# A change to a kernel

A Trainium2 kernel in Tile. Each change is traced through the code before it is run; then its result is given, and at the end why.

## The inputs

From the reference program:

~~~python
D_MODEL = 1024
BATCH = 1
SEQ = 512
DEPTH = 2
GRID_W = 64
CTX_LEN = 256
N_MIXERS = 2
N_MLA = (DEPTH + 1) // 2
N_HYENA = DEPTH // 2
MLA_HEADS = 16
QK_NOPE = 64
QK_ROPE = 32
QK_DIM = QK_NOPE + QK_ROPE
V_HEAD = 64
Q_LORA = 512
KV_LORA = 256
ROPE_THETA = 10000.0
Q_BLOCK = 128
HY_BANDS = 16
HY_POS_DIM = 1 + 2 * HY_BANDS
HY_FILTER_HIDDEN = 64
HY_DECAY_SLOW = math.log(100.0) / 1.5
HY_DECAY_FAST = math.log(100.0) / 0.3
HY_FILTER_INIT = 0.02
D_FF = 2816
EPS = 1e-6
F32 = jnp.float32
DEPTH_2 = 1
SSM_WIDTH = D_MODEL // 2
SSM_GROUP_SIZE = 16
SSM_GROUPS = SSM_WIDTH // SSM_GROUP_SIZE
SSM_STATE = 64
DT_MIN = 1e-3
DT_MAX = 1e-1
POOL_WIDTH = D_MODEL // 2
POOL_WINDOWS = (2, 4, 8, 16)
POOL_GROUPS = len(POOL_WINDOWS)
POOL_GROUP = POOL_WIDTH // POOL_GROUPS
N_IN = 2 * SSM_WIDTH + 2 * POOL_WIDTH + 2 * D_MODEL
_drawn_inputs = setup_inputs
def setup_inputs(seed=0):
    out = dict(first_inputs(seed))
    for name, value in second_inputs(seed + 1).items():
        if name != "x":
            out[name + "_2"] = value
    return out
def setup_inputs(seed=0):
    import zlib
    import numpy as np
    out = dict(_drawn_inputs(seed))
    spreads = {}
    factors = {'mla_g_q': 8.0,
     'hy_b_out': 8.0,
     'ffn_conv_b': 2.734,
     'b_in_2': 7.982,
     'ssm_log_dt_2': 45.384,
     'ssm_lam_re_2': 64.0,
     'ssm_lam_im_2': 38.432,
     'ssm_b_re_2': 54.736,
     'ssm_b_im_2': 58.968,
     'ssm_c_re_2': 56.36,
     'ssm_c_im_2': 55.88,
     'ssm_b_glu_2': 54.767}
    for name, (base, spread) in spreads.items():
        noise = np.random.default_rng([zlib.crc32(name.encode()), seed]).standard_normal(out[name].shape)
        drawn = base * np.exp(spread * noise) if base else spread * noise
        out[name] = jnp.asarray(drawn.astype(out[name].dtype))
    for name, factor in factors.items():
        out[name] = (out[name] * factor).astype(out[name].dtype)
    return out
~~~

## The kernel

This version passes the check below. Parts that the changes do not touch are left out, as marked.

~~~python
import math
from contextlib import ExitStack
import numpy as np
import concourse.bass as bass
import concourse.tile as tile
from concourse import mybir
F32 = mybir.dt.float32
F32R = mybir.dt.float32r
AF = mybir.ActivationFunctionType
ALU = mybir.AluOpType
AX = mybir.AxisListType
PSUM = bass.MemoryType.PSUM
DRAM = bass.MemoryType.DRAM
D = 1024
L = 512
LC = 256
KT = 8
H = 16
DFF = 2816
NP = 22
EPS = 1e-6
QK_SCALE = 1.0 / math.sqrt(96)
G = 32
T = 8
NJ = L // T
TWO_PI = 2.0 * math.pi
MAGIC = 12582912.0
# ... lines 28 to 31 left out
HYX = ((), (), (0,1), (2, 3, 4, 5, 6, 7))
VEC = {}
# ... lines 34 to 41 left out
NVEC = _off
def _cols(v):
    return np.asarray(v).reshape(-1, 128).T
# ... lines 45 to 60 left out
    def blocks(w, kt):
        k, n = w.shape
        nm = n // 128
        a = w.reshape(kt, 128, nm, 128).transpose(2, 0, 1, 3).reshape(nm * kt, 128, 128)
        a = a.reshape(nm * kt // 8, 8, 128, 128).transpose(0, 2, 1, 3)
        return a.reshape(nm * kt // 8, 128, 1024)
# ... lines 67 to 90 left out
    order = []
# ... lines 92 to 101 left out
    order = [0, 1, 2, 3] + [b for i in range(4) for b in (8 + i, 12 + i)] + [4, 5, 6, 7]
# ... lines 103 to 110 left out
    def hn(a):
        return a.reshape(2, 16, 64).transpose(0, 2, 1).reshape(128, 16)
# ... lines 113 to 115 left out
    def hb(a):
        return a.reshape(2, 16, 64, 16).transpose(0, 2, 1, 3).reshape(128, 256)
    def hc(a):
        return a.reshape(2, 16, 16, 64).transpose(0, 3, 1, 2).reshape(128, 256)
# ... lines 120 to 162 left out
def build(nc, tc, A, dbg=None):
# ... lines 164 to 166 left out
    def dump(name, ap):
        if name in dbg:
            nc.sync.dma_start(out=dbg[name], in_=ap)
    const = es.enter_context(tc.tile_pool(name="const", bufs=1))
    es_w = ExitStack()
    rawb = 4
    wp = es_w.enter_context(tc.tile_pool(name="wp", bufs=4))
    dram = es.enter_context(tc.tile_pool(name="dram", bufs=1, space=DRAM))
    vecs = const.tile([128, NVEC], F32, name="vecs")
    ident = const.tile([128, 128], F32, name="ident")
    ones = const.tile([128, 128], F32, name="ones")
    epst = const.tile([128, 1], F32, name="epst")
    dummy = const.tile([128, 1], F32, name="dummy")
    mods = const.tile([128, 96], F32, name="mods")
    moda = const.tile([128, 64], F32, name="moda")
    c2 = const.tile([128, 16], F32, name="c2")
# ... lines 183 to 185 left out
    def V(name, i=0, n=1):
        o = VEC[name][0] + i
        return vecs[:, o:o + n]
    def low(n):
        return tc.high_priority(offset=-n)
    def opool(es_, name, bufs, **kw):
        if "space" not in kw:
            kw["reuse_waits"] = "tile"
        return es_.enter_context(tc.tile_pool(name=name, bufs=bufs, **kw))
    class Stream:
        def __init__(self, src, name, width=1024, ahead=1):
            self.src, self.name, self.blk, self.w, self.ahead = src, name, {}, width, ahead
        def load(self, b):
            if b in self.blk or b >= self.src.shape[0]:
                return
            w = self.w
            raw = wp.tile([128, w], F32, name=f"r_{self.name}_{b}", tag="raw", bufs=rawb)
            nc.sync.dma_start(out=raw, in_=self.src[b])
            hi = wp.tile([128, w], F32R, name=f"h_{self.name}_{b}", tag="whi")
            lo = wp.tile([128, w], F32R, name=f"l_{self.name}_{b}", tag="wlo")
            act.activation(hi, raw, AF.Copy)
            dve.tensor_tensor(out=lo, in0=raw, in1=hi.bitcast(F32), op=ALU.subtract)
            self.blk[b] = (hi, lo)
        def block(self, b):
            for i in range(self.ahead + 1):
                self.load(b + i)
            return self.blk[b]
        def unit(self, u):
            hi, lo = self.block(u // 8)
            o = (u % 8) * 128
            return hi[:, o:o + 128], lo[:, o:o + 128]
    def split(dsthi, dstlo, src):
        act.activation(dsthi, src, AF.Copy)
        dve.tensor_tensor(out=dstlo, in0=src, in1=dsthi.bitcast(F32), op=ALU.subtract)
    def mm3(ps, w, a, start, stop):
        pe.matmul(ps, w[0], a[0], start=start, stop=False)
        pe.matmul(ps, w[0], a[1], start=False, stop=False)
        pe.matmul(ps, w[1], a[0], start=False, stop=stop)
    def chunk(ps, ws, u0, acts, sl, hook=None):
        n = len(acts)
        for k in range(n):
            mm3(ps, ws.unit(u0 + k), (acts[k][0][:, sl], acts[k][1][:, sl]), k == 0, k == n - 1)
            if hook is not None:
                next(hook, None)
    FULL = slice(0, L)
    HALVES = (slice(0, 256), slice(256, 512))
    def lead(pss, ws, u0s, acts, mid=None):
        n = len(acts)
        for sl in HALVES:
            for k in range(n):
                if mid is not None and sl is HALVES[0] and k == 3:
                    mid()
                for ps, u0 in zip(pss, u0s):
                    mm3(ps[:, sl], ws.unit(u0 + k), (acts[k][0][:, sl], acts[k][1][:, sl]), k == 0, k == n - 1)
    def affine(tp, t, rs, g, sh, hi, lo):
        w = t.shape[-1]
        y = tp.tile([128, 256], F32, name="ny", tag="ny", bufs=3)[:, :w]
        dve.scalar_tensor_tensor(out=y, in0=t, scalar=g, in1=rs, op0=ALU.mult, op1=ALU.mult)
        if sh is None:
            act.activation(hi, y, AF.Copy)
            return dve.tensor_tensor(out=lo, in0=y, in1=hi.bitcast(F32), op=ALU.subtract)
        else:
            act.activation(hi, y, AF.Identity, bias=sh)
            return dve.scalar_tensor_tensor(out=lo, in0=y, scalar=sh, in1=hi.bitcast(F32), op0=ALU.add, op1=ALU.subtract)
    def pair_tiles(pool, name, n, w=L, tag=None):
        his = [pool.tile([128, w], F32R, name=f"{name}h{k}", tag=tag or f"{name}h{k}") for k in range(n)]
        los = [pool.tile([128, w], F32R, name=f"{name}l{k}", tag=tag or f"{name}l{k}") for k in range(n)]
        return his, los
    def residual_gemm(pp, ws, acts, evac, u_of=lambda m: m * 8, klead=2, nhalf=2, nxt=None, norm=None, at={}):
        if callable(acts):
            n = KT
        else:
            n, acts = len(acts), acts.__getitem__
        def done(m, sl, ps):
            evac(m, sl, ps)
            if norm is not None:
                norm.add(m, sl)
        pss = [pp.tile([128, L], F32, name="ps_r", tag="mm") for _ in range(klead)]
        for k in range(n):
            if k in at:
                at[k]()
            for m in range(klead):
                mm3(pss[m], ws.unit(u_of(m) + k), acts(k), k == 0, k == n - 1)
        acts = [acts(k) for k in range(n)]
        for m in range(klead):
            done(m, FULL, pss[m])
        for m in range(klead, KT - nhalf):
            ps = pp.tile([128, L], F32, name="ps_r", tag="mm")
            chunk(ps, ws, u_of(m), acts, FULL)
            done(m, FULL, ps)
        if not nhalf:
            return
        if nxt is not None:
            for b in range(3):
                nxt.load(b)
        tc.keep_in_program_order(act.activation(dummy, epst, AF.Sqrt))
        for i, sl in enumerate(HALVES):
            for m in range(KT - nhalf, KT):
                ps = pp.tile([128, L], F32, name="ps_r", tag="mm")
                chunk(ps[:, :256], ws, u_of(m), acts, sl)
                if i == 1 and m == KT - nhalf:
                    norm.stat(0)
                done(m, sl, ps[:, :256])
        norm.apply(0)
    def M(l, part, k=0, n=8):
        o = l * 48 + part * 8 + k
        return mods[:, o:o + n]
    gM0, gC0, gF0, gM1, gF1, gb1 = [moda[:, 8 * i:8 * i + 8] for i in range(6)]
    shc = moda[:, 48:56]
    def gain(dst, sc, g):
        dve.scalar_tensor_tensor(out=dst, in0=sc, scalar=1.0, in1=g, op0=ALU.add, op1=ALU.mult)
    def mod_row(mpool, cb, n):
        raw = mpool.tile([128, 1024], F32, name="mr", tag="mr", bufs=2)
        nc.sync.dma_start(out=raw, in_=A["modT"][n - 16])
        dve.tensor_tensor_reduce(raw, raw, cb, 1.0, 0.0, ALU.mult, ALU.add, mods[:, n:n + 1])
    def mod_bias(n0, n1):
        dve.tensor_tensor(out=mods[:, n0:n1], in0=mods[:, n0:n1], in1=V("modb", n0, n1 - n0), op=ALU.add)
    def load_cb(mpool):
        cb = mpool.tile([128, 1024], F32, name="cb")
        nc.sync.dma_start(out=cb, in_=A["crow"].broadcast_to([128, 1024]))
        act.activation(cb, cb, AF.Silu)
        return cb
    act.activation(c2, c2, AF.Silu)
    es_a = ExitStack()
    rp = opool(es_a, "rp", 1, side="right")
    tp = opool(es_a, "tp0", 2, side="right")
    x0 = [rp.tile([128, L], F32, name=f"x0_{k}") for k in range(KT)]
    cts = [rp.tile([128, LC], F32, name=f"ct{k}") for k in range(KT)]
    def again(k, name):
        return rp.tile([128, L], F32, name=name, tag=f"x0_{k}")
    def againc(k, name):
        return rp.tile([128, LC], F32, name=name, tag=f"ct{k}")
    pp = opool(es_a, "pp0", 5, space=PSUM)
    psm = [pp.tile([2, 512], F32, name=f"psm{i}", tag="mm") for i in range(4)]
    def hyena_inputs(hp, t, n1):
        for n, sh, src in (("zT", [33, L], A["zT"]), ("fw1", [33, 64], A["fw1"]), ("fw2", [64, 64], A["fw2"]),
                           ("fv", [64, 4], A["fvec"]), ("fw3", [64, 2048], A["fw3"]), ("nt", [128, 4], A["negt"]),
                           ("db", [1, 1024], A["dbias"]), ("dec", [128, 1024], A["decay"].broadcast_to([128, 1024])))[len(t):n1]:
            t[n] = hp.tile(sh, F32, name=n)
            nc.sync.dma_start(out=t[n], in_=src)
    def range_sin(tp, out, a, shape, quarter=False, tag=""):
        n = tp.tile(shape, F32, name="rsn" + tag, tag="rsn" + tag, bufs=1)
# ... lines 328 to 333 left out
        r = tp.tile(shape, F32, name="rsr" + tag, tag="rsr" + tag, bufs=1)
# ... lines 335 to 341 left out
    Hd = dram.tile([2, 8, 128, 512], F32, name="Hd")
    def hyena_filter(hp, tp, pp, t):
        fv = t["fv"]
        src, wgt = t["zT"], t["fw1"]
        for i in range(2):
            ps = pp.tile([128, L], F32, name="psf", tag="mm")
            pe.matmul(ps[:64], wgt, src, start=True, stop=True)
            a = tp.tile([64, L], F32, name="fa", bufs=1)
            dve.tensor_scalar(out=a, in0=ps[:64], scalar1=fv[:, 2 * i:2 * i + 1], scalar2=fv[:, 2 * i + 1:2 * i + 2],
                              op0=ALU.add, op1=ALU.mult)
            g = hp.tile([64, L], F32, name=f"fg{i}")
# ... lines 353 to 357 left out
        for hf in range(2):
            cs = slice(hf * 512, hf * 512 + 512)
            ps = pp.tile([128, L], F32, name="psr", tag="mm")
            pe.matmul(ps[0:1], src[:, 0:1], fw3[:, cs], start=True, stop=True)
            dve.tensor_tensor(out=db[:, cs], in0=ps[0:1], in1=db[:, cs], op=ALU.add)
        w3a = hp.tile([64, 1024], F32, name="w3a")
# ... lines 364 to 366 left out
        W = 256
        for qd in range(4):
# ... lines 369 to 372 left out
            for r in range(4):
                w = tp.tile([128, W], F32, name="win", bufs=4)
                act.activation(w, dec, AF.Exp, scale=t["nt"][:, r:r + 1])
                win.append(w)
            for ab in range(2):
                th, tl = [], []
                for r in range(4):
                    ps = pp.tile([128, L], F32, name="psh", tag="mm")
                    pe.matmul(ps[:, :W], src[:, r::4], w3[ab][:, cs], start=True, stop=True)
                    a = tp.tile([128, W], F32, name="ta")
# ... lines 383 to 385 left out
                    h_ = tp.tile([128, W], F32R, name="tah", bufs=5)
                    l_ = tp.tile([128, W], F32R, name="tal", bufs=5)
# ... lines 388 to 391 left out
                def acc(ps, terms):
                    for i, (o, r) in enumerate(terms):
                        mm3(ps, tabs[o], (th[r], tl[r]), i == 0, i == len(terms) - 1)
# ... lines 395 to 400 left out
                ):
                    ps = pp.tile([128, 2, W], F32, name="pac", tag="mm")
                    acc(ps[:, 0], ta)
                    acc(ps[:, 1], tb)
                    sb = tp.tile([128, W], F32, name="sb")
                    act.activation(sb, ps[:, 1], AF.Copy)
                    for e in range(2):
                        o = tp.tile([128, W], F32, name="ho", bufs=3)
# ... lines 409 to 421 left out
    def mod_load(n0, n1):
        for n in range(n0, n1):
            mraw[n] = wp.tile([128, 1024], F32, name="rmod", tag="raw")
            nc.sync.dma_start(out=mraw[n], in_=A["mod0"][n])
    def mod_mm(n0, n1):
        for n in range(n0, n1):
            k = n % 8
            for i in range(2):
                pe.matmul(psm[2 * (n // 8) + i], c2[:, 2 * k:2 * k + 2], mraw[n][:, i * 512:(i + 1) * 512],
                          start=(k == 0), stop=(k == 7))
    scc = const.tile([128, 16], F32, name="scc")
    def mod_cols(hf):
        scr = [tp.tile([128, L], F32, name="scr", tag="zf", bufs=3)[0:2] for _ in range(2)]
        act.activation(scr[0], psm[2 * hf], AF.Copy)
        dve.tensor_copy(scr[1], psm[2 * hf + 1])
        pst = pp.tile([128, 16], F32, name="pst0", tag="mm")
        for n in range(8):
            pe.transpose(pst[:, 2 * n:2 * n + 2], scr[n // 4][:, (n % 4) * 128:(n % 4 + 1) * 128], ident[0:2, 0:2])
        pv = pst.rearrange("p (j n s) -> p j s n", j=2, s=2)
# ... lines 441 to 447 left out
    def square_add(acc, t, first):
        if first:
            act.activation(acc, t, AF.Square)
        else:
            sq = tp.tile([128, L], F32, name="sqf", tag="sqf")[:, :t.shape[-1]]
            act.activation(sq, t, AF.Square)
            dve.tensor_tensor(out=acc, in0=acc, in1=sq, op=ALU.add)
    def rstd(tiles, dim):
        w = tiles[0].shape[-1]
        acc = tp.tile([128, L], F32, name="saf", tag="saf", bufs=1)[:, :w]
        for k, t in enumerate(tiles):
            square_add(acc, t, k == 0)
        return rstd_of(acc, dim)
    def rstd_of(acc, dim):
        w = acc.shape[-1]
        ps = pp.tile([128, L], F32, name="ps_st", tag="mm")
        pe.matmul(ps[:, :w], ones, acc, start=True, stop=True)
        rs = tp.tile([128, L], F32, name="rsf", tag="rsf", bufs=1)[:, :w]
        act.activation(rs, ps[:, :w], AF.Sqrt, bias=epst, scale=1.0 / dim)
        dve.reciprocal(out=rs, in_=rs)
        return rs
    def modulate(t, g, sh, hi, lo):
        z = tp.tile([128, L], F32, name="zf", tag="zf", bufs=3)[:, :t.shape[-1]]
        act.activation(z, t, AF.Identity, scale=g, bias=sh)
        split(hi, lo, z)
# ... lines 473 to 476 left out
    hx = list(zip(hh, hl))
    hc = list(zip(ch_, cl_))
    ktab = hp.tile([128, L], F32, name="ktab")
# ... lines 480 to 486 left out
    for c0, w in ((0, 1024), (1024, 512)):
        raw = wp.tile([128, w], F32, name="ftr", tag="raw")
        nc.sync.dma_start(out=raw, in_=A["fwt"][:, c0:c0 + w])
        hi = fhp.tile([128, w], F32R, name=f"fth{c0}")
        lo = fhp.tile([128, w], F32R, name=f"ftl{c0}")
# ... lines 492 to 497 left out
    rs = rstd(x0, D)
# ... lines 499 to 509 left out
        for _ in range(3 if n > 11 else 0):
# ... lines 511 to 524 left out
    psx = [pp.tile([128, L], F32, name="psx", tag="mm") for _ in range(3)]
# ... lines 526 to 529 left out
    for _ in filt:
# ... lines 531 to 534 left out
    qtab = mp.tile([128, L], F32, name="qtab")
    nc.sync.dma_start(out=qtab, in_=A["ropet"][:, :L])
    NK = L + LC
    ckvf = [(again(i, f"ckx{i}"), againc(i, f"ckc{i}")) for i in range(2)]
    Kh = [mp.tile([128, NK], F32R, name=f"Kh{i}") for i in range(3)]
    Kl = [mp.tile([128, NK], F32R, name=f"Kl{i}") for i in range(3)]
    ckh, ckl = pair_tiles(mp, "ck", 2, NK)
    cqh, cql = pair_tiles(mp, "cq", 4)
    KC = slice(L, NK)
    cqa = mp.tile([128, L], F32, name="cqa")
# ... lines 545 to 551 left out
    for m in range(3):
        psc.append(pp.tile([128, L], F32, name="psc", tag="mm"))
# ... lines 554 to 557 left out
    def dq(m):
        ps = pp.tile([128, L], F32, name="psq", tag="mm")
        chunk(ps, wdq, m * 8, hx, FULL)
        act.activation(cqh[m], ps, AF.Copy, scale=V("gq", m))
        dve.scalar_tensor_tensor(out=cql[m], in0=ps, scalar=V("gq", m), in1=cqh[m].bitcast(F32),
                                 op0=ALU.mult, op1=ALU.subtract)
        square_add(cqa, ps, m == 0)
    def ckv(sl, src):
        rs = rstd(src, 256)
        for k in range(2):
            y = tp.tile([128, L], F32, name="zf", tag="zf", bufs=3)[:, :src[k].shape[-1]]
            dve.scalar_tensor_tensor(out=y, in0=src[k], scalar=V("gkv", k), in1=rs, op0=ALU.mult, op1=ALU.mult)
            split(ckh[k][:, sl], ckl[k][:, sl], y)
# ... lines 571 to 602 left out
    O = [op_.tile([128, L], F32, name=f"O{k}") for k in range(KT)]
    vt, Qt, Pt, Tt, Ot = {}, {}, {}, {}, {}
    def pjt(tag):
        return pp.tile([128, 1024 if tag == "sc" else L], F32, name="pj_" + tag, tag=tag, bufs=2 if tag in ("sc", "tr") else 1)[:, :L]
    def proj_v(qr, j, tag="pj"):
        uvh, uvl = wuv.block(qr)
        ps = pjt(tag)
# ... lines 610 to 615 left out
        v = ap_.tile([128, 4, 2, 64], F32R, name="v", bufs=12)
# ... lines 617 to 620 left out
    def proj_k(h, part, tag="pj"):
        cs = (slice(0, L), KC)[part]
        w_ = cs.stop - cs.start
        psk = pjt(tag)
        for k in range(2):
            mm3(psk[:, :w_], wuk.unit(h + k), (ckh[k][:, cs], ckl[k][:, cs]), k == 0, k == 1)
        for e in range(2):
            b = (h + e) % 3
            act.activation(Kh[b][0:64, cs], psk[64 * e:64 * e + 64, :w_], AF.Copy)
            dve.tensor_tensor(out=Kl[b][0:64, cs], in0=psk[64 * e:64 * e + 64, :w_],
                              in1=Kh[b][0:64, cs].bitcast(F32), op=ALU.subtract)
    def proj_q(h, tag="pj"):
        psq = pjt(tag)
        chunk(psq, wuq, h * 4, cq, FULL)
        qf = ap_.tile([128, L], F32, name="qf", bufs=1)
        dve.tensor_tensor(out=qf, in0=psq, in1=qtab, op=ALU.mult)
        Qh = ap_.tile([128, L], F32R, name="Qh")
        Ql = ap_.tile([128, L], F32R, name="Ql")
        split(Qh, Ql, qf)
        Qt[h] = (Qh, Ql)
    def score(h, i):
# ... lines 642 to 644 left out
        pss = pp.tile([128, 1024], F32, name="pss", tag="sc", bufs=2)
# ... lines 646 to 649 left out
        nm = ap_.tile([128, 1], F32, name="nm", bufs=4)
        dve.tensor_reduce(out=nm, in_=pss[:, :NK], axis=AX.X, op=ALU.max, negate=True)
        p = ap_.tile([128, NK], F32, name="p", bufs=8)
        sm = ap_.tile([128, 1], F32, name="sm", bufs=4)
        act.activation(p, pss[:, :NK], AF.Exp, bias=nm, accum_out=sm)
        rsm = ap_.tile([128, 1], F32, name="rsm", bufs=4)
# ... lines 656 to 658 left out
    def trans(h, j):
        pst = pp.tile([128, L], F32, name="pst", tag="tr", bufs=2)
        for i in range(4):
            pe.transpose(pst[:, i * 128:(i + 1) * 128], Pt[h, i][:, j * 128:(j + 1) * 128], ident)
        pth = ap_.tile([128, L], F32R, name="pth", bufs=4)
        ptl = ap_.tile([128, L], F32R, name="ptl", bufs=4)
        split(pth, ptl, pst)
        Tt[h, j] = (pth, ptl)
    def pv_(h, j):
        if j == 0:
            Ot[h] = pp.tile([128, L], F32, name="pso", tag="pso")
        vw = vt[h // 4, j][:, h % 4].rearrange("p s d -> p (s d)")
        pth, ptl = Tt.pop((h, j))
        pe.matmul(Ot[h], vw, pth, start=(j == 0), stop=False)
        pe.matmul(Ot[h], vw, ptl, start=False, stop=(j == 5))
        if j == 5:
            pso = Ot.pop(h)
            ot = ap_.tile([64, L], F32, name="ot", bufs=1)
            act.activation(ot, pso[64:128, :], AF.Copy)
            dve.tensor_tensor(out=O[h // 2][64 * (h % 2):64 * (h % 2) + 64, :], in0=pso[0:64, :], in1=ot, op=ALU.add)
    proj_k(0, 0, "tr")
    proj_k(0, 1, "pso")
    ps = pjt("tr")
    pe.matmul(ps, ones, cqa, start=True, stop=True)
    act.activation(cqa, ps, AF.Sqrt, bias=epst, scale=1.0 / 512)
# ... lines 684 to 723 left out
    xs = [xp.tile([128, L], F32, name=f"x{k}") for k in range(KT)]
    for k in range(KT):
        nc.sync.dma_start(out=xs[k], in_=A["xT"][k])
    H_ = opool(es, "H", 1)
    tp = opool(es, "tp", 2)
    pp = opool(es, "pp", 6, space=PSUM)
    def tmp(name, dt_=F32, shape=(128, L)):
        return tp.tile(list(shape), dt_, name=name, tag="tmp", bufs=5)
    ph = ExitStack()
    hp = opool(ph, "hpo", 1)
    oh, ol = pair_tiles(hp, "o", KT)
# ... lines 735 to 738 left out
    def resid(g):
        def ev(m, sl, ps):
            dve.scalar_tensor_tensor(out=xs[m][:, sl], in0=ps, scalar=g[:, m:m + 1], in1=xs[m][:, sl],
                                     op0=ALU.mult, op1=ALU.add)
        return ev
    class Norm:
        def __init__(self, out, scale=None, eps=epst):
            self.out, self.scale, self.eps = out, scale, eps
            self.acc = None
            self.rest, self.rs = [[], []], [None, None]
        def add(self, m, sl):
            sc = 1.0 if self.scale is None else self.scale(m)
            if m == 0:
                self.acc = tp.tile([128, L], F32, name="acc", tag="acc", bufs=1)
                act.activation(self.acc, xs[m], AF.Square, scale=sc)
            elif sl is FULL:
                sq = tp.tile([128, L], F32, name="sqf", tag="sqf", bufs=2)
                act.activation(sq, xs[m], AF.Square, scale=sc)
                dve.tensor_tensor(out=self.acc, in0=self.acc, in1=sq, op=ALU.add)
            else:
                sq = tp.tile([128, 256], F32, name="sqh", tag="sqh", bufs=4)
                act.activation(sq, xs[m][:, sl], AF.Square, scale=sc)
                self.rest[HALVES.index(sl)].append(sq)
        def stat(self, i):
            parts = [self.acc[:, HALVES[i]]] + self.rest[i]
            sd = tp.tile([128, 2], F32, name="sd", tag="sd", bufs=2)
            cols = [pp.tile([128, 1], F32, name="st", tag="bg", bufs=2) for _ in range(2)]
            for j, a in enumerate(parts):
                for b in range(2):
                    pe.matmul(cols[b], a[:, b * 128:(b + 1) * 128], ones[:, 0:1], start=(j == 0),
                              stop=(j == len(parts) - 1))
            for b in range(2):
                act.activation(sd[:, b:b + 1], cols[b], AF.Sqrt, bias=self.eps, scale=1.0 / D)
            dve.reciprocal(out=sd, in_=sd)
            ps = pp.tile([128, L], F32, name="rs", tag="mm")[:, :256]
            for b in range(2):
                pe.matmul(ps[:, b * 128:(b + 1) * 128], sd[:, b:b + 1].to_broadcast([128, 128]), ident,
                          start=True, stop=True)
            self.rs[i] = ps
        def apply(self, i):
            for k in range(KT):
                self.last = self.out(k, HALVES[i], self.rs[i])
        def mid(self):
            self.stat(1)
            self.apply(1)
    def modulated(g, sh, his, los):
        def out(k, sl, rs):
            return affine(tp, xs[k][:, sl], rs, g[:, k:k + 1], None if sh is None else sh[:, k:k + 1],
                          his[k][:, sl], los[k][:, sl])
        return out
    up = Stream(A["wup"][0], "up0")
    hh, hl = pair_tiles(H_, "h", KT)
    nrm = Norm(modulated(gF0, M(0, 3), hh, hl))
    residual_gemm(pp, Stream(A["wo"], "wo"), list(zip(oh, ol)), resid(M(0, 2)), nxt=up, norm=nrm)
    dump("x1", xs[3])
    ph.close()
    es_o.close()
    def conv3(ps, o, w0, w1, w2, b):
        act.activation(o, ps, AF.Identity, scale=w1, bias=b)
        dve.scalar_tensor_tensor(out=o[:, 1:L], in0=ps[:, 0:L - 1], scalar=w0, in1=o[:, 1:L], op0=ALU.mult, op1=ALU.add)
        dve.scalar_tensor_tensor(out=o[:, 0:L - 1], in0=ps[:, 1:L], scalar=w2, in1=o[:, 0:L - 1], op0=ALU.mult, op1=ALU.add)
    def ffn(l, ws, hh, hl, pre, norm, nxt, bg):
        ph = ExitStack()
        hp = opool(ph, f"hpf{l}", 1)
        gen = bg(ph)
        hx = list(zip(hh, hl))
        def step(n):
            with low(60), tc.issue_after(pre.last.ins):
                for _ in range(n):
                    next(gen, None)
        def pace(every):
            i = 0
            while True:
                i += 1
                if i % every == 0:
                    step(1)
                yield
        hook = pace((4, 2)[l])
        def fcw(tap, ch):
            return V("fcw", l * 132 + tap * 44 + ch)
        first = [None]
        def pair(p):
            if p == 0:
                psa, psg, first[0] = [pp.tile([128, L], F32, name="psl", tag="mm") for _ in range(3)]
                lead([psa, psg, first[0]], ws, [0, 8, 16], hx, pre.mid)
            else:
                if p == 1:
                    psa = first[0]
                else:
                    psa = pp.tile([128, L], F32, name="psa", tag="mm")
                    chunk(psa, ws, p * 16, hx, FULL, hook)
                psg = pp.tile([128, L], F32, name="psg", tag="mm")
                chunk(psg, ws, p * 16 + 8, hx, FULL, hook)
            oa, og = tmp("oa"), tmp("og")
            for ps, o, ch in ((psa, oa, p), (psg, og, 22 + p)):
                conv3(ps, o, fcw(0, ch), fcw(1, ch), fcw(2, ch), V("fcb", l * 44 + ch))
            act.activation(og, og, AF.Silu)
            dve.tensor_tensor(out=oa, in0=oa, in1=og, op=ALU.mult)
            mh = hp.tile([128, L], F32R, name=f"mh{p}", tag="mh", bufs=12)
            ml = hp.tile([128, L], F32R, name=f"ml{p}", tag="ml", bufs=12)
            split(mh, ml, oa)
            return mh, ml
        def down(hf, ms, **kw):
            wd = Stream(A["wdn"][l * 2 + hf], f"dn{l}{hf}")
            residual_gemm(pp, wd, ms, resid(M(l, 5)), u_of=lambda m: m * 11, **kw)
        ms = [pair(p) for p in range(12)]
        down(0, ms[:11], nhalf=0)
        ms = ms[11:] + [pair(p) for p in range(12, 22)]
        step(1000)
# ... lines 848 to 870 left out
    def hyena(ws, hh, hl, pre, norm, nxt):
# ... lines 872 to 874 left out
        x1t = [hp.tile([128, L], F32, name=f"x1_{i}") for i in range(KT)]
        bi = hp.tile([128, 24], F32, name="bi")
        fx = hp.tile([128, 24, 2], F32, name="fx")
        ph2 = ExitStack()
        hp = opool(ph2, "hpy2", 1)
        ft = wp.tile([128, 1024], F32, name="ft2", tag="raw", bufs=rawb)
        iv = hp.tile([128, 1024], F32, name="iv")
        nc.sync.dma_start(out=ft, in_=A["fwt"][:, :1024])
        nc.sync.dma_start(out=iv, in_=A["ivt"])
        fth = hp.tile([128, 1024], F32R, name="fth2")
        ftl = hp.tile([128, 1024], F32R, name="ftl2")
# ... lines 886 to 893 left out
        hx = list(zip(hh, hl))
        def zconv(ps, o, ch):
            conv3(ps, o, V("hcw", ch), V("hcw", 24 + ch), V("hcw", 48 + ch), bi[:, ch:ch + 1])
            dve.tensor_tensor(out=o[:, ::L - 1], in0=o[:, ::L - 1], in1=fx[:, ch], op=ALU.subtract)
        W = 256
        def ltt(**kw):
            with low(250):
                dve.tensor_tensor(**kw)
        def fft(q, vh, vl):
            t256 = lambda name, tag, bufs=1: hp.tile([128, W], F32, name=name, tag=tag, bufs=bufs)
            hf, cs = q // 2, slice((q % 2) * W, (q % 2) * W + W)
            AB = {}
            for nm, rr in (("A", (0, 2)), ("B", (1, 3))):
                for ri in range(2):
                    gs = pp.tile([128, 2, W], F32, name="pg", tag="bg", bufs=2)
# ... lines 909 to 917 left out
            Y = [[None] * 2 for _ in range(4)]
            for f in range(4):
                x2 = []
                Hs = hp.tile([128, 2, W], F32, name="Hs", tag="Hs", bufs=2)
# ... lines 922 to 940 left out
            E = {}
# ... lines 942 to 947 left out
            Z = [[None] * 2 for _ in range(4)]
# ... lines 949 to 959 left out
        def inverse(q, Z):
            for i2 in range(2):
                i = 2 * q + i2
                py = pp.tile([128, 4, 128], F32, name="py", tag="bg", bufs=2)
                for r in range(4):
                    for ri in range(2):
                        pe.matmul(py[:, r], Z[r][ri][:, i2 * 128:(i2 + 1) * 128],
                                  iv[:, (ri * 4 + r) * 128:(ri * 4 + r + 1) * 128], start=(ri == 0), stop=(ri == 1))
                act.activation(x1t[i].rearrange("p (m r) -> p m r", r=4), py.rearrange("p r m -> p m r"), AF.Copy)
        def x1_proj(i):
            p1 = pp.tile([128, L], F32, name="p1", tag="mm")
            chunk(p1, ws, pos[0], hx, FULL)
            pos[0] += 8
            o1 = tmp("o1")
            zconv(p1, o1, i)
            return o1
        def x1_mul(i, o1):
            dve.tensor_tensor(out=o1, in0=o1, in1=x1t[i], op=ALU.mult)
            oh[i] = hpx.tile([128, L], F32R, name=f"oh{i}", tag=f"x1_{i}")
            ol[i] = hpx.tile([128, L], F32R, name=f"ol{i}")
            split(oh[i], ol[i], o1)
        pos, held = [0], []
        for q in range(4):
            vh = hp.tile([128, 4, W], F32R, name="vh", bufs=1)
            vl = hp.tile([128, 4, W], F32R, name="vl", bufs=1)
            for i2 in range(2):
                i = 2 * q + i2
                if i != 1:
                    pv = pp.tile([128, L], F32, name="pv", tag="mm")
                px = pp.tile([128, L], F32, name="px", tag="mm")
                if i == 0:
                    pv1 = pp.tile([128, L], F32, name="pv", tag="mm")
                    lead([pv, px, pv1], ws, [0, 8, 16], hx, pre.mid)
                else:
                    if i == 1:
                        pv = pv1
                    else:
                        chunk(pv, ws, pos[0], hx, FULL)
                    chunk(px, ws, pos[0] + 8, hx, FULL)
                pos[0] += 16
                ov, ox = tmp("ov"), tmp("ox")
                zconv(pv, ov, 16 + i)
                zconv(px, ox, 8 + i)
                vv = tmp("vv", shape=(128, 4, 128))
                dve.tensor_tensor(out=vv.rearrange("p r m -> p m r"), in0=ov.rearrange("p (m r) -> p m r", r=4),
                                  in1=ox.rearrange("p (m r) -> p m r", r=4), op=ALU.mult)
                pt = pp.tile([128, 4, 128], F32, name="pt", tag="bg", bufs=2)
# ... lines 1007 to 1010 left out
            Z = fft(q, vh, vl)
            if q < 3:
                inverse(q, Z)
            for i in HYX[q]:
# ... lines 1015 to 1017 left out
                else:
                    held.append((i, o1))
        def last():
            inverse(3, Z)
            for i, o1 in held:
                x1_mul(i, o1)
# ... lines 1024 to 1029 left out
    nrm = Norm(modulated(gF1, M(1, 3), h1, l1))
# ... lines 1031 to 1033 left out
    def cmul(outr, outi, ar, ai, br, bi_, t0, t1):
        dve.tensor_tensor(out=t0, in0=ar, in1=br, op=ALU.mult)
        dve.tensor_tensor(out=t1, in0=ai, in1=bi_, op=ALU.mult)
        dve.tensor_tensor(out=outr, in0=t0, in1=t1, op=ALU.subtract)
        dve.tensor_tensor(out=t0, in0=ar, in1=bi_, op=ALU.mult)
        dve.tensor_tensor(out=t1, in0=ai, in1=br, op=ALU.mult)
        dve.tensor_tensor(out=outi, in0=t0, in1=t1, op=ALU.add)
    Kd = dram.tile([G, 16, 15, 16], F32, name="Kd")
    Wkd = dram.tile([4, 128, 1024], F32, name="Wkd")
    Wid = dram.tile([4, 128, 1024], F32, name="Wid")
    Wod = dram.tile([4, 128, 1024], F32, name="Wod")
    Td = dram.tile([3, 128, 1024], F32, name="Td")
    def ssm_prep(ph):
        tp = opool(ph, "tps", 1)
        def big(name, shape=(128, 8, 8, 16)):
            return tp.tile(list(shape), F32, name=name, tag="big", bufs=4)
        sv = tp.tile([128, 48], F32, name="sv")
        bc = tp.tile([128, 4, 16, 16], F32, name="bc")
# ... lines 1052 to 1055 left out
        def s16():
            cnt[0] += 1
            return tp.tile([128, 16], F32, name=f"s16_{cnt[0]}")
        def tt(a, b, op):
            o = s16()
            dve.tensor_tensor(out=o, in0=a, in1=b, op=op)
            return o
# ... lines 1063 to 1070 left out
        PWr = tp.tile([128, 9, 16], F32, name="PWr")
        PWi = tp.tile([128, 9, 16], F32, name="PWi")
# ... lines 1073 to 1083 left out
        t0 = tp.tile([128, 8, 16], F32, name="ct0")
        t1 = tp.tile([128, 8, 16], F32, name="ct1")
        nci = tp.tile([128, 16, 16], F32, name="nci")
        dve.tensor_scalar(out=nci, in0=bc[:, 3], scalar1=-1.0, scalar2=None, op0=ALU.mult)
        zt = tp.tile([128, 112], F32, name="zt")
        nc.gpsimd.memset(zt, 0.0)
        dd = tp.tile([128, 32], F32, name="dd")
# ... lines 1091 to 1094 left out
        for b in range(2):
            gs = slice(8 * b, 8 * b + 8)
            def bcst(a):
                return a[:, gs].unsqueeze(2).to_broadcast([128, 8, 16])
# ... lines 1099 to 1105 left out
            for hf in range(2):
                r0, g0 = 64 * hf, 16 * hf + 8 * b
                pk = pp.tile([128, 8, 16], F32, name="pk", tag="bg", bufs=2)
# ... lines 1109 to 1115 left out
                kst = tp.tile([128, 8, 16], F32, name="kst", bufs=2)
                act.activation(kst, pk, AF.Copy)
                dg = tp.tile([128, 8, 16], F32, name="dg", bufs=1)[96:128]
# ... lines 1119 to 1127 left out
            for i in range(0, 8, 2):
                pt = pp.tile([128, 2, 2, 128], F32, name="ptw", tag="bg", bufs=2)
# ... lines 1130 to 1161 left out
        for _ in range(3):
# ... lines 1163 to 1166 left out
        TR, TI = [big(n, (128, 16, NJ)) for n in ("TR", "TI")]
# ... lines 1168 to 1174 left out
        while n < NJ:
            h = n // 2
            br = tp.tile([128, 16, 1], F32, name=f"br{n}")
            bi_ = tp.tile([128, 16, 1], F32, name=f"bi{n}")
# ... lines 1179 to 1188 left out
        for i, t in enumerate((TR, TI, R8)):
            nc.sync.dma_start(out=Td[i], in_=t.rearrange("p g j -> p (g j)"))
        yield
    gfn = const.tile([128, 8], F32, name="gfn")
    dve.tensor_tensor(out=gfn, in0=V("fing", 0, 8), in1=V("ng2", 0, 8), op=ALU.mult)
    h1, l1 = pair_tiles(H_, "h", KT)
    fe = const.tile([128, 8], F32, name="fe")
    eps2 = const.tile([128, 1], F32, name="eps2")
    nc.gpsimd.memset(eps2, EPS * EPS)
    act.activation(fe, V("fing", 0, 8), AF.Square)
    act.activation(fe, fe, AF.Sqrt, bias=epst)
    def fnorm(k, sl, rs):
        return dve.scalar_tensor_tensor(out=xs[k][:, sl], in0=xs[k][:, sl], scalar=V("fing", k), in1=rs,
                                        op0=ALU.mult, op1=ALU.mult)
    class Two:
        def __init__(self):
            self.a = Norm(modulated(gfn, None, h1, l1), scale=lambda m: fe[:, m:m + 1], eps=eps2)
            self.b = Norm(fnorm)
        def add(self, m, sl):
            self.a.add(m, sl)
        def stat(self, i):
            self.a.stat(i)
        def apply(self, i):
            self.a.apply(i)
            self.last = self.a.last
        def mid(self):
            self.a.mid()
            self.last = self.a.last
        def rest(self, part):
            for m in range(KT if part == 0 else 0):
                self.b.add(m, FULL)
            for i in range(2 * part):
                self.b.stat(i)
                self.b.apply(i)
    w2 = Stream(A["win2"], "win2")
    two = Two()
    ffn(1, up, hh, hl, nrm, lambda: two, w2, ssm_prep)
    dump("x5", xs[3])
    ph = ExitStack()
    hp = opool(ph, "hp2", 1)
    hh, hl = h1, l1
    hx = list(zip(hh, hl))
    ws = w2
    pos_ = [0]
    Ud = dram.tile([512, T, NJ], F32, name="Ud")
    Yd = [dram.tile([128, T, NJ], F32, name=f"Yd{q}") for q in range(4)]
    def proj(m, func, out, hook=None):
        ps = pp.tile([128, L], F32, name="psp", tag="mm")
        chunk(ps, ws, pos_[0], hx, FULL, hook)
        pos_[0] += 8
        act.activation(out, ps, func, bias=V("bin2", m))
    p0 = [pp.tile([128, L], F32, name=f"pl{i}", tag="mm") for i in range(3)]
    lead(p0, ws, [0, 8, 16], hx, two.mid)
    for m in range(4):
        if m < 3:
            ps = p0[m]
        else:
            ps = pp.tile([128, L], F32, name="psp", tag="mm")
            chunk(ps, ws, m * 8, hx, FULL)
        ua = tmp("ua", shape=(128, T, NJ))
        act.activation(ua.rearrange("p s j -> p j s"), ps.rearrange("p (j s) -> p j s", s=T), AF.Identity,
# ... lines 1250 to 1252 left out
    def ssm_main(pa):
        ap_ = opool(pa, "ap2", 1)
        big = lambda n: ap_.tile([128, 16, NJ], F32, name=n)
# ... lines 1256 to 1260 left out
        for q in range(4):
            w = ap_.tile([128, 8, 128], F32, name="wi", tag=("bt0", "bt1", "XR", "XI")[q])
            nc.sync.dma_start(out=w.rearrange("p g n -> p (g n)"), in_=Wid[q])
            wi.append(w)
        U = ap_.tile([128, G, NJ], F32, name="U")
# ... lines 1266 to 1269 left out
        for q in range(4):
            pb = pp.tile([128, 8, NJ], F32, name="pb", tag="bg", bufs=2)
# ... lines 1272 to 1278 left out
        XR, XI = big("XR"), big("XI")
# ... lines 1280 to 1283 left out
        XS = [big("XR"), big("XI")]
# ... lines 1285 to 1292 left out
        for i in range(4):
            w = ap_.tile([128, 8, 128], F32, name="wo", tag=("bt0", "bt1", "TR_", "TI_")[i])
            nc.sync.dma_start(out=w.rearrange("p g n -> p (g n)"), in_=Wod[i])
            wo.append(w)
        for i in range(4):
            w = ap_.tile([128, 8, 128], F32, name="wk", tag=("wk", "R8_", "BR", "BI")[i])
# ... lines 1299 to 1301 left out
        for q in range(4):
            py = pp.tile([128, 8, NJ], F32, name="py2", tag="bg", bufs=2)
# ... lines 1304 to 1316 left out
    pwh = hq.tile([128, 512], F32R, name="pwh")
    pwl = hq.tile([128, 512], F32R, name="pwl")
# ... lines 1319 to 1321 left out
    def pool_proj(gi, hook=None):
        ub = hq.tile([128, L], F32, name="ub", bufs=2)
        zb = hq.tile([128, L], F32, name="zb", bufs=2)
        proj(8 + gi, AF.Identity, ub, hook)
        proj(12 + gi, AF.Silu, zb, hook)
        ubz[gi] = (ub, zb)
# ... lines 1328 to 1343 left out
    def pool_out(gi):
        zb = ubz.pop(gi)
        ps = pp.tile([128, L], F32, name="psp", tag="mm")
        mm3(ps, (pwh[:, gi * 128:(gi + 1) * 128], pwl[:, gi * 128:(gi + 1) * 128]), (ybh[gi], ybl[gi]), True, True)
        yb = tmp("ybf")
        dve.scalar_tensor_tensor(out=yb, in0=ps, scalar=V("pscale", gi), in1=zb, op0=ALU.mult, op1=ALU.mult)
        split(ybh[gi], ybl[gi], yb)
# ... lines 1351 to 1367 left out
    za = [hq.tile([128, L], F32, name=f"za{m}", tag="ub", bufs=2) for m in range(2)]
# ... lines 1369 to 1371 left out
    for m in range(2, 4):
        za.append(hq.tile([128, L], F32, name=f"za{m}", tag="zb", bufs=2))
# ... lines 1374 to 1376 left out
    def gates(m, r, pool=None, hook=None, **kw):
        for i in range(2):
            r.append(pool.tile([128, L], F32, name="gate", **kw) if pool else tmp("gate"))
            proj(16 + 8 * i + m, AF.Sigmoid, r[-1], hook)
            if i == 0:
                yield
        yield r
# ... lines 1384 to 1387 left out
    for _ in ssm:
# ... lines 1389 to 1394 left out
    yg = [bp.tile([128, L], F32, name=f"yg{m}") for m in range(4)]
    ygh = [bp.tile([128, L], F32R, name=f"ygh{m}", tag=f"mg{m}") for m in range(4)]
    ygl = [bp.tile([128, L], F32R, name=f"ygl{m}", tag=f"mg{4 + m}") for m in range(4)]
    yah, yal = pair_tiles(bp, "ya", 4)
    for m in range(4):
        yc = bp.tile([128, T, NJ], F32, name="yc", tag=f"yah{m}")
# ... lines 1401 to 1409 left out
    for m in range(4):
        ps = pp.tile([128, L], F32, name="psp", tag="mm")
        chunk(ps, wg, m * 4, list(zip(ygh, ygl)), FULL)
        gt = tmp("gt")
        act.activation(gt, ps, AF.Sigmoid, bias=V("bglu", m))
# ... lines 1415 to 1421 left out
    for m in range(KT):
# ... lines 1423 to 1426 left out
        psa = pp.tile([128, L], F32, name="psp", tag="mm")
        chunk(psa, wab, m * 8, list(zip(yah, yal)), FULL)
        psb = pp.tile([128, L], F32, name="psp", tag="mm")
        chunk(psb, wab, m * 8 + 4, list(zip(ybh, ybl)), FULL)
        g_ = bp.tile([128, L], F32, name=f"mgf{m}", tag=f"mg{m}")
        dve.tensor_tensor(out=sa, in0=sa, in1=psa, op=ALU.mult)
        dve.tensor_tensor(out=sb, in0=sb, in1=psb, op=ALU.mult)
        dve.tensor_tensor(out=g_, in0=sa, in1=sb, op=ALU.add)
        mg.append(g_)
        if m in (0, 2):
            two.rest(m // 2)
    mh, ml = pair_tiles(H_, "h", KT)
    for k in range(KT):
        split(mh[k], ml[k], mg[k])
    def ev2(m, sl, ps):
        dve.tensor_tensor(out=xs[m][:, sl], in0=ps, in1=xs[m][:, sl], op=ALU.add)
    def fout(k, sl, rs):
        y = tmp("fo", shape=(128, 256))
        dve.scalar_tensor_tensor(out=y, in0=xs[k][:, sl], scalar=V("fng2", k), in1=rs, op0=ALU.mult, op1=ALU.mult)
        return nc.sync.dma_start(out=A["out"][k][:, sl], in_=y)
    nrm = Norm(fout)
    residual_gemm(pp, Stream(A["wout2"], "wout2"), list(zip(mh, ml)), ev2, norm=nrm)
    nrm.mid()
    ph.close()
    es.close()
def kernel(**inputs):
    import concourse.bacc as bacc
    from concourse.bass_utils import run_bass_kernel_spmd
    arrays = host_inputs(inputs)
    nc = bacc.Bacc("TRN2", target_bir_lowering=False, num_devices=1)
    aps = {}
    for name, a in arrays.items():
        aps[name] = nc.dram_tensor(name, a.shape, mybir.dt.from_np(a.dtype), kind="ExternalInput").ap()
    aps["out"] = nc.dram_tensor("out", (8, 128, 512), F32, kind="ExternalOutput").ap()
    with tile.TileContext(nc) as tc:
        build(nc, tc, aps)
    r = run_bass_kernel_spmd(nc, [arrays], core_ids=[0])
    out = r.results[0]["out"]
    return np.ascontiguousarray(out.reshape(1024, 512).T).reshape(1, 512, 1024)
~~~

## The check

Each version is built for the chip and then run in the instruction-level simulator with its race detector on. The run must end, and the outputs must be finite and agree with the reference within bounds. A version can fail by a data race, a semaphore race, a deadlock, NaN or inf, wrong values, a read of memory that it has not written, or a refusal by the build. The simulator fills memory that was never written with NaN and refuses most reads of bytes that still belong to an earlier tile. Tile gives a tile its slot at its first write; tiles of one tag take their slots in the order in which the code first writes them, while other ready work may be reordered; a deadlock over slots is found when the kernel is built. The race detector takes semaphore waits and drains, with what follows from them, as order. Queue order serves between TensorE's matmuls and transposes, except in the row-tile case below; on another engine it does not order a compute instruction's write after an earlier compute instruction's read, whatever the distance. It also counts as data races, when nothing orders them, two engines on one PSUM bank and 32-partition quadrant, reads included; two matmuls from different row tiles of one tiling mode into one bank and quadrant; and two Pool instructions in which different Q7 cores both read or both write the same 16 partitions, the cores being counted from each operand's start partition. A wait on an engine's compute instruction covers its earlier compute instructions. Most reads of SBUF or PSUM bytes last written under another tensor's name are refused, padding included.

## Change 1, to the kernel above

~~~diff
--- before.py
+++ after.py
@@ -229,14 +229,16 @@
                 next(hook, None)
     FULL = slice(0, L)
     HALVES = (slice(0, 256), slice(256, 512))
-    def lead(pss, ws, u0s, acts, mid=None):
+    def lead(pss, ws, u0s, acts, norm=None):
         n = len(acts)
         for sl in HALVES:
             for k in range(n):
-                if mid is not None and sl is HALVES[0] and k == 3:
-                    mid()
+                if norm is not None and sl is HALVES[0]:
+                    norm.during(k)
                 for ps, u0 in zip(pss, u0s):
                     mm3(ps[:, sl], ws.unit(u0 + k), (acts[k][0][:, sl], acts[k][1][:, sl]), k == 0, k == n - 1)
+        if norm is not None:
+            norm.order.close()
     def affine(tp, t, rs, g, sh, hi, lo):
         w = t.shape[-1]
         y = tp.tile([128, 256], F32, name="ny", tag="ny", bufs=3)[:, :w]
@@ -279,14 +281,19 @@
             for b in range(3):
                 nxt.load(b)
         tc.keep_in_program_order(act.activation(dummy, epst, AF.Sqrt))
+        def spread():
+            for _ in range(4):
+                yield
+            norm.apply(0)
+            yield
+        norm.order.enter_context(tc.manual_schedule(engines={mybir.EngineType.PE}))
         for i, sl in enumerate(HALVES):
             for m in range(KT - nhalf, KT):
                 ps = pp.tile([128, L], F32, name="ps_r", tag="mm")
-                chunk(ps[:, :256], ws, u_of(m), acts, sl)
+                chunk(ps[:, :256], ws, u_of(m), acts, sl, spread() if i == 1 and m == KT - 1 else None)
                 if i == 1 and m == KT - nhalf:
                     norm.stat(0)
                 done(m, sl, ps[:, :256])
-        norm.apply(0)
     def M(l, part, k=0, n=8):
         o = l * 48 + part * 8 + k
         return mods[:, o:o + n]
@@ -743,6 +750,7 @@
         return ev
     class Norm:
         def __init__(self, out, scale=None, eps=epst):
+            self.order = ExitStack()
             self.out, self.scale, self.eps = out, scale, eps
             self.acc = None
             self.rest, self.rs = [[], []], [None, None]
@@ -770,17 +778,20 @@
             for b in range(2):
                 act.activation(sd[:, b:b + 1], cols[b], AF.Sqrt, bias=self.eps, scale=1.0 / D)
             dve.reciprocal(out=sd, in_=sd)
+            self.rs[i] = sd
+        def apply(self, i):
+            sd = self.rs[i]
             ps = pp.tile([128, L], F32, name="rs", tag="mm")[:, :256]
             for b in range(2):
                 pe.matmul(ps[:, b * 128:(b + 1) * 128], sd[:, b:b + 1].to_broadcast([128, 128]), ident,
                           start=True, stop=True)
-            self.rs[i] = ps
-        def apply(self, i):
             for k in range(KT):
-                self.last = self.out(k, HALVES[i], self.rs[i])
-        def mid(self):
-            self.stat(1)
-            self.apply(1)
+                self.last = self.out(k, HALVES[i], ps)
+        def during(self, k):
+            if k == 2:
+                self.stat(1)
+            if k == 5:
+                self.apply(1)
     def modulated(g, sh, his, los):
         def out(k, sl, rs):
             return affine(tp, xs[k][:, sl], rs, g[:, k:k + 1], None if sh is None else sh[:, k:k + 1],
@@ -820,7 +831,7 @@
         def pair(p):
             if p == 0:
                 psa, psg, first[0] = [pp.tile([128, L], F32, name="psl", tag="mm") for _ in range(3)]
-                lead([psa, psg, first[0]], ws, [0, 8, 16], hx, pre.mid)
+                lead([psa, psg, first[0]], ws, [0, 8, 16], hx, pre)
             else:
                 if p == 1:
                     psa = first[0]
@@ -989,7 +1000,7 @@
                 px = pp.tile([128, L], F32, name="px", tag="mm")
                 if i == 0:
                     pv1 = pp.tile([128, L], F32, name="pv", tag="mm")
-                    lead([pv, px, pv1], ws, [0, 8, 16], hx, pre.mid)
+                    lead([pv, px, pv1], ws, [0, 8, 16], hx, pre)
                 else:
                     if i == 1:
                         pv = pv1
@@ -1204,6 +1215,7 @@
         def __init__(self):
             self.a = Norm(modulated(gfn, None, h1, l1), scale=lambda m: fe[:, m:m + 1], eps=eps2)
             self.b = Norm(fnorm)
+            self.order = ExitStack()
         def add(self, m, sl):
             self.a.add(m, sl)
         def stat(self, i):
@@ -1211,8 +1223,8 @@
         def apply(self, i):
             self.a.apply(i)
             self.last = self.a.last
-        def mid(self):
-            self.a.mid()
+        def during(self, k):
+            self.a.during(k)
             self.last = self.a.last
         def rest(self, part):
             for m in range(KT if part == 0 else 0):
@@ -1238,7 +1250,7 @@
         pos_[0] += 8
         act.activation(out, ps, func, bias=V("bin2", m))
     p0 = [pp.tile([128, L], F32, name=f"pl{i}", tag="mm") for i in range(3)]
-    lead(p0, ws, [0, 8, 16], hx, two.mid)
+    lead(p0, ws, [0, 8, 16], hx, two)
     for m in range(4):
         if m < 3:
             ps = p0[m]
@@ -1446,7 +1458,9 @@
         return nc.sync.dma_start(out=A["out"][k][:, sl], in_=y)
     nrm = Norm(fout)
     residual_gemm(pp, Stream(A["wout2"], "wout2"), list(zip(mh, ml)), ev2, norm=nrm)
-    nrm.mid()
+    nrm.stat(1)
+    nrm.apply(1)
+    nrm.order.close()
     ph.close()
     es.close()
 def kernel(**inputs):
~~~

### Trace

1. The diff, in order.
   - `lead`: `mid` at k == 3 becomes `norm.during(k)` on every k of the first half. `norm.order.close()` is added at the end.
   - `residual_gemm`: a generator `spread` is added, and a `manual_schedule` for PE is entered on `norm.order`. The hook rides on the chunk for i == 1, m == 7, and the trailing `norm.apply(0)` is removed.
   - `Norm.__init__`: an `ExitStack` named `order`.
   - `Norm.stat` now stores `sd` (tag "sd", 2 buffers). `apply` makes the "rs" PSUM tile (tag "mm") and its two matmuls. `mid` gives way to `during` (stat at 2, apply at 5).
   - The callers in `pair` and `hyena` pass `pre`.
   - `Two` gets its own `order` and `during`. The `lead` on `p0` takes `two`.
   - The tail calls `nrm.stat(1)`, `nrm.apply(1)` and `nrm.order.close()`.

2. Does the `spread` hook reach `apply(0)` in every call? `chunk` calls `next(hook, None)` once after each `mm3`. Trips k=0..3 take the four bare yields, and the fifth call, at k=4, runs `norm.apply(0)`. For "wo" n = 8. For the second down half, `ms[11:]` (one) plus pairs 12..21 (ten) gives n = 11. For "wout2" n = 8. All exceed 4, so apply(0) runs exactly once. The calls at k=5 and later get the last yield's return or `None`. Calls with `nhalf=0` return before this code and open no schedule.

3. Is `self.rs[0]` set by then? Loop order is (i0,m6), (i0,m7), (i1,m6), (i1,m7). After the chunk of (i1,m6), `norm.stat(0)` runs. Its parts are `acc[:, 0:256]` and `rest[0]`, which holds two sq tiles from (i0,m6) and (i0,m7). The chunk of (i1,m7) comes next, so `sd = self.rs[0]` is a tile that was written by Sqrt and then reciprocal.

4. Does apply(0) in mid-chunk read unfinished data? It reads `xs[k][:, 0:256]` for k 0..7. Those for m 0..5 were updated in full, and those for 6 and 7 at i = 0, earlier in program order. The pending `done(7, HALVES[1])` touches columns 256..511 only. The final `fout` reads the same left half and writes "fo" tiles that go out by DMA. No value changes.

5. Does apply(0) overwrite operands that this GEMM still reads? `modulated` writes `his[k]`/`los[k]` in pool `H_`. The GEMM's own operands are oh/ol for "wo" and mh/ml in hp for the down half. For "wout2" the operands are in `H_`, but `fout` writes no `H_` tile. The hyena call sits in partly unseen lines, yet its operands are the "oh"/"ol" tiles of `hpx`. Earlier readers of the old h tiles precede the new first write in program order, and Tile draws the waits on the slots.

6. PSUM: could the "rs" matmuls disturb the open accumulation of `ps_r`? The Trainium skill's PSUM page says a starting matmul clears has-written bits only over its own 2 KiB bank and quadrants. "rs" is a separate [128, 512] fp32 tile, 2 KiB, hence another bank. The same holds for `cols`, one bank each. Within "rs", b = 0 and b = 1 both start and stop on disjoint columns. The second clears bits but no data, and nothing accumulates afterwards.

7. Banks: "mm" has 6 and "bg" 2, eight in all. In the window the "mm" first writes run ps6, ps7, ps6', ps7', rs0, then the three lead tiles, then rs1. At rs0, ps7' is open and earlier tiles need only their evacuations, so at most five are held. At k=5 of lead, three lead tiles and rs1 are live. rs0 may still be draining, which makes five, and its readers (DVE) need no later PE work.

8. Can PE order now form a cycle? Inside the window TensorE follows program order. Each PE instruction must depend only on earlier lines.
   - `stat(0)` needs `acc` and `rest[0]`: earlier.
   - rs0 needs sd0: earlier.
   - Lead k=0 needs h[0] left half from `apply(0)`: earlier.
   - `stat(1)` at k=2 needs `rest[1]`, appended by `done` of (i1,m6) and (i1,m7): earlier.
   - rs1 at k=5 needs sd1: earlier.
   - The second half of lead reads columns 256..511 of h, written by `apply(1)` at k=5 of the first half: earlier.

   No line waits for a later PE instruction.

9. Weight slots: `nxt.load(b)` for three blocks precedes the halves loop in both versions, and the sequence of `ws.unit` calls is unchanged, so tags "raw", "whi" and "wlo" are first written in the same order. Counting on `bufs=4`, blocks 6, 7 and n0, n1, n2 would make five. However, `es_w` and `rawb` point to another setup of wp in the left-out lines 684 to 723, so that count cannot be formed. What matters is whether PE order adds a need: block 3 of the next stream is wanted at lead k=0, after all readers of the old stream's blocks in program order. It adds none.

10. Small SBUF tags. "sd" has 2 buffers: sd0 is last read by rs0 and sd1 is written later. "sqh" has 4 buffers and four tiles per norm. "acc" has one buffer and is last read in `stat(1)`. It is replaced only by the next norm's m == 0, which comes after lead. In `Two.rest(1)` the order is stat(0), apply(0), stat(1), apply(1) on `self.b`, and each sd is read before a third is made.

11. "bg" slots at `stat(1)`: the background generator is exhausted by `step(1000)` before the down call of ffn, and steps run only in pairs p >= 1, after lead closed the order. `mod_row` as printed uses DMA and VectorE. The body of bg_mods is left out.

12. `Two.during(0)` reads `self.a.last` before `a.apply(1)`. Is it defined? `Two.apply(0)` ran in the down GEMM through `spread` and set it. `pre.last.ins` in `step` is used after lead, when `apply(1)` has set it.

13. Contexts: `norm.order` is entered once per norm. The "wo" norm closes in ffn(0)'s lead, `two.order` in the lead on `p0`, and the last one explicitly before `es.close()`. Each norm but the last passed to `residual_gemm` is the one later handed to a lead, as far as printed; the return of ffn and the end of hyena are left out. Pools close and open inside the window (`ph.close()`, `es_o.close()`, "hpf0"). Their waits point at earlier readers, which does not contradict PE program order. The Trainium skill does not say how `manual_schedule` treats PE work traced before the window; that stays a residual risk.

14. New operands: `sd[:, b:b+1].to_broadcast([128,128])` and `ident` are the same fp32 SBUF operands as before. The output is PSUM and only its place moved.

15. Weighing: no data path reads before its write, no slot count exceeds its pool by the change, and the PE order is a valid topological order. The riskiest new access is the rs0 matmul inside the open `ps_r` group. It closes on `ps = pp.tile([128, L], F32, name="rs", tag="mm")` being its own bank, with sd0 made one chunk earlier. The forecast is a pass, with remaining doubt on the builder's handling of the ordered window.

Verdict before the run: it passes the check (chance of passing: 86 in 100).

### Result

The version deadlocked.

~~~text
DeadlockException: Deadlock detected!
Tile h_dn01_10_7637 (needed by I-7639, InstActivation from kernel.py::206) is waiting for a slot of tag 'whi' of pool 'wpb' (bufs=5); all of that tag's slots are held by h_dn01_8_7551, h_dn01_9_7581, h_hyin_0_7597, h_hyin_1_7603, h_hyin_2_7609.
Tile r_hyin_4_8088 (needed by I-8089, InstDMACopy from kernel.py::203) is waiting for a slot of tag 'raw' of pool 'wpb' (bufs=3); all of that tag's slots are held by ft2_7851, r_dn01_10_7635, r_hyin_3_7876.
If the tiles on a line above must be live at the same time, raise bufs= for their tag or give some of them another tag.
  line 1475, in kernel: with tile.TileContext(nc) as tc:
~~~

## Trying a fix

The `whi` line shows five slots held by `h_dn01_8`, `h_dn01_9` and `h_hyin_0` to `h_hyin_2`, while `h_dn01_10` waits. With n = 11, m = 6 reads units 66..76 and m = 7 reads 77..87: blocks 8, 9 and 10. Blocks 8 and 9 are loaded before `nxt.load(b)` takes three slots; block 10 is sixth. Chunk (i0, m7) needs block 10, whose slot needs block 8's release after (i1, m6). The new `manual_schedule` puts (i0, m7) first on PE: a cycle. The `raw` line follows, `r_dn01_10` being unread. The three tail blocks must fit beside the prefetch, so it may take two. With n = 8 the tail has two blocks and three still fit. Layer 1's down shares this line. Keeping PE order retains the change.

~~~diff
--- before.py
+++ after.py
@@ -279,5 +279,5 @@
             return
         if nxt is not None:
-            for b in range(3):
+            for b in range(3 if n == KT else 2):
                 nxt.load(b)
         tc.keep_in_program_order(act.activation(dummy, epst, AF.Sqrt))
~~~

Blocks 8, 9, 10 and two prefetched ones make five, so (i0, m7) gets its weights without a release from later PE work. The third block of the next stream is now loaded in `lead`; it takes block 8's slot after (i1, m6), earlier in PE order, and block 3 takes another tail slot. Its `raw` tile now follows `ft2`, whose readers are left out but likely need no later PE work. A later window could still hide a second fault. Chance of passing: 83 in 100.

The patched version passed the check.

The run shows that two prefetched blocks leave room for the three tail blocks, though it was not run on a chip. The message names only layer 0's second down half, so that the same fault stood in layer 1's rests on the shared line. The patch cures the fault and leaves PE's fixed order whole. It gives up the early load of the next stream's third block in those two places. That readers of `ft2` need no later PE work was a guess at left-out lines. The condition `n == KT` names the case by stride; another stride would need its own count.

## Why change 1 failed

The tries give the cause. The rule that decides it is Tile's: tiles of one tag get their slots in the order of their first writes, and a slot is free only after the last access to the tile in it. When all of a tag's slots are held by tiles whose last access is PE's, as here, a fixed PE order must therefore place one of those accesses before any PE instruction that needs the tile waiting for a slot.

Before the change PE was not held to program order here. The m = 6 chunk of the second half could run ahead of those m = 7 matmuls of the first that read block 10, and free the oldest slot, which likely protected these lines.

On a chip. The build stops while the instructions are being ordered, so no program exists and nothing reaches a chip.

The trace in hindsight. Step 9 went wrong. Its count of "blocks 6, 7 and n0, n1, n2" fits only the streams with n = 8. Step 2 had already found n = 11 for the second down half, but step 9 did not apply `m * 11`.

It then let the unseen pool size end the count, and asked only about block 3 of the next stream. "It adds none" treats an unchanged load order as an unchanged need. Yet the printed `for i, sl in enumerate(HALVES):` goes back in its second pass to a block that the first pass has already read. The size five itself stands only in the message.

Step 8's "No line waits for a later PE instruction" checked data and left out slot releases. Step 15 repeats this as "the PE order is a valid topological order". Its "no slot count exceeds its pool by the change" is false too: under the fixed order six `whi` tiles must be live against five slots.

To carry over. When a change fixes an engine's program order over a loop that revisits streamed tiles, count the tag's live tiles for each stream's own stride, prefetched ones included. Check that no tile's slot is freed only by a reader placed after that tile's first use.
